# A change to a kernel

A Trainium2 kernel in Tile for eight cores. Each change is traced through the code before it is run; then its result is given, and at the end why.

## The inputs

From the reference program:

~~~python
D_MODEL = 1024
BATCH = 1
SEQ = 512
DEPTH = 1
GRID_W = 64
CTX_LEN = 256
MLA_HEADS = 8
QK_NOPE = 64
QK_ROPE = 32
QK_HEAD = QK_NOPE + QK_ROPE
V_HEAD = 64
Q_LORA = 256
KV_LORA = 128
AXIS_DIM = QK_ROPE // 2
ROPE_BASE = 10000.0
Q_BLOCK = 128
MLA_WIDTH = MLA_HEADS * V_HEAD
GMLP_GROUPS = 8
GMLP_GROUP_DIM = 64
GMLP_WIDTH = GMLP_GROUPS * GMLP_GROUP_DIM
CHUNK = 128
D_MIX = MLA_WIDTH + GMLP_WIDTH
KV_COLS = KV_LORA + QK_ROPE
Q_START = KV_COLS
U_START = KV_COLS + Q_LORA
V_START = U_START + GMLP_WIDTH
IN_COLS = V_START + GMLP_WIDTH
D_FF = 2816
N_MOD = 9
EPS = 1e-6
kernel_name = "hymba_mla_gmlp_macaron_dit_layer"
_drawn_inputs = setup_float32
def setup_float32(seed: int = 0) -> dict:
    key = jax.random.key(0)
    ks = jax.random.split(key, 26)
    f32 = jnp.float32
    def dense(k, shape, fan_in, gain=1.0):
        return jax.random.normal(k, shape, f32) * (gain * fan_in ** -0.5)
    def gain_vec(k, shape):
        return 1.0 + 0.02 * jax.random.normal(k, shape, f32)
    L = DEPTH
    return {
        "x": jax.random.normal(ks[0], (BATCH, SEQ, D_MODEL), f32),
        "c": jax.random.normal(ks[1], (BATCH, D_MODEL), f32),
        "ctx": jax.random.normal(ks[2], (BATCH, CTX_LEN, D_MODEL), f32),
        "c_ctx": jax.random.normal(ks[3], (D_MODEL,), f32),
        "w_ada": dense(ks[4], (L, D_MODEL, N_MOD * D_MODEL), D_MODEL, 0.5),
        "b_ada": 0.02 * jax.random.normal(ks[5], (L, N_MOD * D_MODEL), f32),
        "norm1_w": gain_vec(ks[6], (L, D_MODEL)),
        "ffn1_w1": dense(ks[7], (L, D_MODEL, D_FF), D_MODEL),
        "ffn1_w3": dense(ks[8], (L, D_MODEL, D_FF), D_MODEL),
        "ffn1_w2": dense(ks[9], (L, D_FF, D_MODEL), D_FF),
        "norm2_w": gain_vec(ks[10], (L, D_MODEL)),
        "w_in": dense(ks[11], (L, D_MODEL, IN_COLS), D_MODEL),
        "q_a_norm_w": gain_vec(ks[12], (L, Q_LORA)),
        "w_uq": dense(ks[13], (L, Q_LORA, MLA_HEADS * QK_HEAD), Q_LORA),
        "kv_a_norm_w": gain_vec(ks[14], (L, KV_LORA)),
        "w_ukv": dense(ks[15], (L, KV_LORA, MLA_HEADS * (QK_NOPE + V_HEAD)), KV_LORA),
        "q_norm_w": gain_vec(ks[16], (L, QK_HEAD)),
        "k_norm_w": gain_vec(ks[17], (L, QK_HEAD)),
        "v_norm_w": gain_vec(ks[18], (L, GMLP_GROUPS, GMLP_GROUP_DIM)),
        "w_s": dense(ks[19], (L, GMLP_GROUPS, CHUNK, CHUNK), CHUNK),
        "b_s": gain_vec(ks[20], (L, GMLP_GROUPS, CHUNK)),
        "w_out": dense(ks[21], (L, D_MIX, D_MODEL), D_MIX),
        "norm3_w": gain_vec(ks[22], (L, D_MODEL)),
        "ffn2_w1": dense(ks[23], (L, D_MODEL, D_FF), D_MODEL),
        "ffn2_w3": dense(ks[24], (L, D_MODEL, D_FF), D_MODEL),
        "ffn2_w2": dense(ks[25], (L, D_FF, D_MODEL), D_FF),
    }
def setup_float32(seed=0):
    import zlib
    import numpy as np
    out = dict(_drawn_inputs(seed))
    spreads = {}
    factors = {'ctx': 8.0,
     'c_ctx': 2.791,
     'b_ada': 2.837,
     'norm1_w': 8.0,
     'norm2_w': 8.0,
     'q_a_norm_w': 30.691,
     'w_uq': 2.962,
     'kv_a_norm_w': 35.809,
     'q_norm_w': 26.722,
     'k_norm_w': 30.375,
     'v_norm_w': 34.678,
     'b_s': 34.398,
     'norm3_w': 37.916}
    for name, (base, spread) in spreads.items():
        noise = np.random.default_rng([zlib.crc32(name.encode()), seed]).standard_normal(out[name].shape)
        drawn = base * np.exp(spread * noise) if base else spread * noise
        out[name] = __import__('jax').numpy.asarray(drawn.astype(out[name].dtype))
    for name, factor in factors.items():
        out[name] = (out[name] * factor).astype(out[name].dtype)
    return out
def setup_inputs():
    return {k: jnp.asarray(v).astype(jnp.bfloat16) for k, v in setup_float32(0).items()}
~~~

## The kernel

This version passes the check below.

~~~python
import numpy as np
import concourse.bass as bass
from concourse import mybir
BF = mybir.dt.bfloat16
F32 = mybir.dt.float32
FH = mybir.dt.float16
I32 = mybir.dt.int32
ALU = mybir.AluOpType
ACT = mybir.ActivationFunctionType
X = mybir.AxisListType.X
RG = [list(range(8))]
EPS = 1e-6
GSC = 1.0 / 64
RSS = 10.20185195878799
RSR, RSB, RSC = 2.5264356169986852, -1.675414360244762, 2.767891360046134
CORES = ("core_a", "core_b", "hbm")
def input_shard_spec():
    return {
        "ffn1_w1": (None, None, CORES),
        "ffn1_w3": (None, None, CORES),
        "ffn1_w2": (None, CORES, None),
        "ffn2_w1": (None, None, CORES),
        "ffn2_w3": (None, None, CORES),
        "ffn2_w2": (None, CORES, None),
        "w_uq": (None, None, CORES),
        "w_ukv": (None, None, CORES),
        "w_s": (None, CORES, None, None),
        "b_s": (None, CORES, None),
        "v_norm_w": (None, CORES, None),
    }
def rope_tables():
    rows = np.repeat(np.arange(8, dtype=np.float32), 64)
    cols = np.tile(np.arange(64, dtype=np.float32), 8)
    inv = (10000.0 ** (-np.arange(0, 16, 2, dtype=np.float32) / 16)).astype(np.float32)
    ar, ac = rows[:, None] * inv, cols[:, None] * inv
    ang = np.concatenate([ar, ar, ac, ac], axis=-1)
    sign = np.array(([-1.0] * 8 + [1.0] * 8) * 2, dtype=np.float32)
    cs = np.concatenate([np.cos(ang), np.sin(ang) * sign], axis=-1).astype(np.float32)
    return np.ascontiguousarray(cs.reshape(4, 128, 64).transpose(1, 0, 2))
PERM = [8 + i for i in range(8)] + list(range(8)) + [24 + i for i in range(8)] + [16 + i for i in range(8)]
SWAP = ((0, 8), (8, 0), (16, 24), (24, 16))
MT = [(0, 128), (128, 128), (256, 96)]
F = "fine"
def step(g):
    for v in g:
        if v is not F:
            return
def weave(main, *sides):
    for i, _ in enumerate(main):
        for start, g in sides:
            if i >= start:
                step(g)
def drain(*gens):
    live = list(gens)
    while live:
        live = [g for g in live if next(g, "end") != "end"]
def seq(*gens):
    for g in gens:
        yield from g
def pause(n):
    for _ in range(n):
        yield
def kernel(tc, ins, outs):
    nc = tc.nc
    with tc.manual_schedule(), \
            tc.sbuf_pool(name="sb", bufs=1) as sb, \
            tc.tile_pool(name="wk", bufs=2) as wk, \
            tc.tile_pool(name="dr", bufs=1, space=bass.MemoryType.DRAM) as dr, \
            tc.tile_pool(name="ps", bufs=2, space=bass.MemoryType.PSUM) as ps:
        body(tc, nc, ins, outs[0], sb, wk, dr, ps)
def body(tc, nc, ins, out, sb, wk, dr, ps):
    V, S, T, P, Q = nc.vector, nc.scalar, nc.tensor, nc.gpsimd, nc.sync
    def mk(name, shape, dt=BF):
        return sb.tile(shape, dt, name=name)
    def up_ps():
        return ps.tile([128, 2, 256], F32, tag="up", bufs=3, name="up")
    def dn_ps():
        return ps.tile([128, 512], F32, tag="dn", bufs=2, name="dn")
    def ms_ps(shape, dt=F32):
        return ps.tile(shape, dt, tag="ms", bufs=3, name="ms")
    mall1 = mk("mall1", [128, 8, 2, 2], F32)
    mall2 = mk("mall2", [128, 8, 7, 2], F32)
    rc1 = [mk(f"rc1_{c}", [128, 2, 8, 128], FH) for c in range(3)]
    rc2 = [mk(f"rc2_{c}", [128, 2, 8, 128]) for c in range(2)]
    rc3 = [mk(f"rc3_{c}", [128, 8, 128]) for c in range(4)]
    latA = [mk(f"latA{c}", [128, 2 if c == 0 else 4, 8, 32], FH) for c in range(3)]
    h2A = [mk(f"h2A{c}", [128, 8, 8, 32], FH) for c in range(2)]
    h3A = [mk(f"h3A{c}", [128, 8, 8, 32]) for c in range(2)]
    outS = [mk(f"outS{c}", [128, 1024]) for c in range(4)]
    shared = [mall1, mall2, *rc1, *rc2, *rc3, *latA, *h2A, *h3A, *outS]
    ccm = tc.collective(replica_groups=RG, shared_outs=[t[:] for t in shared], sems=len(shared))
    cc = ccm.__enter__()
    slot = {id(t): s for t, s in zip(shared, cc.sems)}
    def send(t, d, s, **kw):
        return cc.remote_dma_broadcast_einops(d, s, remote_sem=slot[id(t)], **kw)
    def arrive(t, n):
        cc.wait_inc(slot[id(t)], n, acquire=[t[:]])
    A2A = dict(rearrange="R (S p) (c e) -> S (c p) R e", sizes=dict(p=16, e=128))
    cvec = mk("cvec", [16, 128])
    nvec = mk("nvec", [24, 128])
    def ldvec(dst, i, n):
        a = ins[n]
        a = a.rearrange("(o d) -> o d", o=1) if len(a.shape) == 1 else a
        Q.dma_start(out=dst[i * 8:(i + 1) * 8, :], in_=a[0].rearrange("(t p) -> t p", p=128))
    ldvec(cvec, 0, "c")
    ldvec(cvec, 1, "c_ctx")
    tiny = mk("tiny", [1, 2], F32)
    V.memset(tiny[:], 0.0)
    def preload(func):
        S.activation(tiny[:, 1:2], tiny[:, 0:1], func)
    preload(ACT.Silu)
    spid = S.partition_id()
    wada = ins["w_ada"][0].rearrange("(k p) f -> p k f", p=128)
    wa1 = mk("wa1", [128, 8, 256])
    wa2 = wk.tile([128, 8, 896], BF, tag="big", bufs=1, name="wa2")
    S.dma_start(out=wa1[:], in_=wada[:, :, 0:2048].rearrange("p k (r f) -> r p k f", r=8)[bass.ds(spid, 1)].rearrange("r p k f -> (r p) k f"))
    bada1 = mk("bada1", [1, 256])
    bada2 = mk("bada2", [1, 896])
    S.dma_start(out=bada1[:], in_=ins["b_ada"][:, 0:2048].rearrange("o (r f) -> r o f", r=8)[bass.ds(spid, 1)].rearrange("r o f -> (r o) f"))
    identf = mk("identf", [128, 128], F32)
    V.memset(identf[:], 1.0)
    P.affine_select(out=identf[:], in_=identf[:], compare_op=ALU.is_equal, fill=0.0, base=0, pattern=[[-1, 128]], channel_multiplier=1)
    xt = [mk(f"xt{c}", [128, 2, 1024]) for c in range(3)]
    xsrc = [ins["ctx"][0], ins["x"][0][0:256], ins["x"][0][256:512]]
    def ldx(c):
        Q.dma_start(out=xt[c][:], in_=xsrc[c].rearrange("(t p) d -> p t d", p=128))
    ldx(0)
    for i, n in enumerate(["norm1_w", "norm2_w", "norm3_w"]):
        ldvec(nvec, i, n)
    w13 = [(mk("w1_1", [128, 8, 352])[:], mk("w3_1", [128, 8, 352])[:], mk("w2_1", [128, 3, 1024])[:])]
    def ldw(q, f, n):
        w = w13[f - 1][n]
        if n < 2:
            q.dma_start(out=w, in_=ins[f"ffn{f}_w{(1, 3)[n]}"][0].rearrange("(k p) f -> p k f", p=128))
        else:
            w2d = ins[f"ffn{f}_w2"][0]
            q.dma_start(out=w[:, 0:2, :], in_=w2d[0:256].rearrange("(k p) d -> p k d", p=128))
            q.dma_start(out=w[0:96, 2, :], in_=w2d[256:352])
    ldw(Q, 1, 0)
    scr = dr.tile([16, 1], F32, name="scr")
    gates = [0]
    def hold(ap):
        i = gates[0]
        gates[0] += 1
        Q.dma_start(out=scr[i:i + 1, :], in_=ap)
    ident = mk("ident", [128, 128])
    V.tensor_copy(ident[:], identf[:])
    identh = mk("identh", [128, 128], FH)
    V.tensor_copy(identh[:], identf[:])
    ones = mk("ones", [128, 64], FH)
    V.memset(ones[:], 1.0)
    hilo = mk("hilo", [1, 2, 2])
    V.memset(hilo[:, :, 0:1], 1.0)
    V.memset(hilo[:, :, 1:2], 0.0)
    scf = mk("scf", [128, 2, 8], F32)
    sc = mk("sc", [128, 8, 2, 2])
    def rsqrt(xs, shape, tag):
        y, z, u, w = (wk.tile(shape, F32, tag=tag + c, name=tag + c) for c in "yzuw")
        V.tensor_scalar(y[:].bitcast(I32), xs.bitcast(I32), -0.5, float(0x5F3759DF - 2**31), ALU.mult, ALU.add)
        yield F
        if len(shape) == 2:
            for i in range(shape[1]):
                V.scalar_tensor_tensor(z[:, i:i + 1], y[:, i:i + 1], y[:, i:i + 1], xs[:, i:i + 1], ALU.mult, ALU.mult)
        else:
            V.tensor_tensor(z[:], y[:], y[:], ALU.mult)
            yield F
            V.tensor_tensor(z[:], z[:], xs, ALU.mult)
        yield F
        V.scalar_tensor_tensor(u[:], z[:], RSB, z[:], ALU.add, ALU.mult)
        V.scalar_tensor_tensor(w[:], z[:], -RSR, y[:], ALU.add, ALU.mult)
        yield F
        V.scalar_tensor_tensor(y[:], u[:], RSC, w[:], ALU.add, ALU.mult)
        yield F
        return y
    pv = ms_ps([128, 40], BF)
    T.transpose(pv[:, 0:16], cvec[:], ident[0:16, 0:16])
    S.activation(scf[:], pv[:, 0:16].rearrange("p (v t) -> p v t", v=2), ACT.Silu)
    scv = sc[:].rearrange("p t v h -> p v t h")
    V.tensor_copy(scv[:, :, :, 0], scf[:])
    V.tensor_tensor(scv[:, :, :, 1], scf[:], scv[:, :, :, 0], ALU.subtract)
    nw = mk("nw", [128, 3, 8], F32)
    mloc1 = mk("mloc1", [128, 2, 2], F32)
    mloc2 = mk("mloc2", [128, 7, 2], F32)
    def ada(n, w, b, dst, mall):
        pm = ms_ps([128, n, 2, 2])
        for i in range(n):
            for k in range(8):
                T.matmul(pm[:, i], w[:, k, i * 128:(i + 1) * 128], sc[:, k], start=(k == 0), stop=False)
            T.matmul(pm[:, i], b[:, i * 128:(i + 1) * 128], hilo[:], start=False, stop=True)
            if i % 3 == 2:
                yield
        V.tensor_reduce(dst[:], pm[:], X, ALU.add)
        arrive(mall, send(mall, mall[:].rearrange("p r m v -> p r (m v)"), dst[:].rearrange("p m v -> p (m v)"), repeat="R p f -> S p R f"))
        yield
    drain(ada(2, wa1, bada1, mloc1, mall1))
    T.transpose(pv[:, 16:40], nvec[:], ident[0:24, 0:24])
    V.tensor_copy(nw[:], pv[:, 16:40].rearrange("p (m t) -> p m t", m=3))
    A1 = mk("A1", [128, 8, 2], F32)
    B1 = mk("B1", [128, 8, 2], F32)
    def mod(mall, i):
        return mall[:].rearrange("p r m v -> p (r m) v")[:, i * 8:(i + 1) * 8, :]
    def fill(n):
        w = up_ps()
        for _ in range(n):
            T.matmul(w[:, 0, :], identh[:], hT[0][:, 0, :], start=True, stop=True)
    held = []
    hT = [mk(f"hT{c}", [128, 8, 256], FH) for c in range(3)]
    xns = {}
    def pre_sq(ch):
        ss = wk.tile([128, 2], F32, tag="pss", name="pss")
        junk = wk.tile([128, 1024], BF, tag="pjunk", bufs=1, name="pjunk")
        S.activation(junk[:], xt[ch][:, 0, :], ACT.Square, accum_out=ss[:, 0:1])
        if ch == 0:
            junk2 = wk.tile([128, 1024], BF, tag="part", bufs=4, name="junk2")
            V.scalar_tensor_tensor(junk2[:], xt[ch][:, 1, :], 1.0, xt[ch][:, 1, :], ALU.mult, ALU.mult, accum_out=ss[:, 1:2])
        else:
            S.activation(junk[:], xt[ch][:, 1, :], ACT.Square, accum_out=ss[:, 1:2])
        return ss
    def pre_xn(ch, ss):
        m = wk.tile([128, 2], F32, tag="pm", name="pm")
        V.tensor_scalar(m[:], ss[:], RSS / 1024, RSS * EPS, ALU.mult, ALU.add)
        r = yield from rsqrt(m[:], [128, 2], "pn")
        xn = xt[ch][:].bitcast(FH)
        for t in range(2):
            V.tensor_scalar(xn[:, t, :], xt[ch][:, t, :], r[:, t:t + 1], None, ALU.mult)
        return xn
    def pre_tr(xn, q):
        pt = ms_ps([128, 4, 256], FH)
        for c in range(4):
            for t in range(2):
                T.transpose(pt[:, c, t * 128:(t + 1) * 128], xn[:, t, (q * 4 + c) * 128:(q * 4 + c + 1) * 128], identh[:])
        return pt
    def pre_mod(ch, pt, q):
        v = 1 if ch == 0 else 0
        for c in range(4):
            cc_ = q * 4 + c
            if q:
                V.tensor_scalar(hT[ch][:, cc_, :], pt[:, c, :], A1[:, cc_, v:v + 1], B1[:, cc_, v:v + 1], ALU.mult, ALU.add)
            else:
                S.activation(hT[ch][:, cc_, :], pt[:, c, :], ACT.Identity, bias=B1[:, cc_, v:v + 1], scale=A1[:, cc_, v:v + 1])
    def pre(ch):
        ss = pre_sq(ch)
        yield from pause(3)
        xn = yield from pre_xn(ch, ss)
        yield from pause(3)
        for q in range(2):
            pt = pre_tr(xn, q)
            pre_mod(ch, pt, q)
            yield
    def part_out(lhs_list, w_list, dt, pt, n, act=True):
        pd = dn_ps()
        for j, (l, w) in enumerate(zip(lhs_list, w_list)):
            T.matmul(pd[:], l, w[:, n * 512:(n + 1) * 512], start=(j == 0), stop=(j == len(lhs_list) - 1))
        if n == 0 or act:
            S.copy(pt[:, n * 512:(n + 1) * 512], pd[:])
        else:
            V.tensor_copy(pt[:, n * 512:(n + 1) * 512], pd[:])
    def ffn(f, rhs, dst):
        w1, w3, w2 = w13[f - 1]
        dt = FH if f == 1 else BF
        gs = []
        for j, (m0, m) in enumerate(MT):
            pu = up_ps()
            for a, w in ((0, w1), (1, w3)):
                for k in range(8):
                    T.matmul(pu[0:m, a, :], w[:, k, m0:m0 + m], rhs(k), start=(k == 0), stop=(k == 7))
                if a == 0:
                    yield
            s = wk.tile([128, 256], F32, tag="silu", bufs=2, name="silu")
            S.activation(s[0:m, :], pu[0:m, 0, :], ACT.Silu)
            g = wk.tile([128, 256], dt, tag=f"g{j}", bufs=2, name=f"g{j}")
            for t in range(2):
                V.scalar_tensor_tensor(g[0:m, t * 128:(t + 1) * 128].rearrange("m (r p) -> m r p", r=8),
                                       pu[0:m, 1, :].rearrange("m (r t p) -> m t r p", t=2, r=8)[:, t], GSC if f == 1 else 1.0,
                                       s[0:m, :].rearrange("m (r t p) -> m t r p", t=2, r=8)[:, t], ALU.mult, ALU.mult)
            gs.append(g)
            held.append(s)
            yield
        inc = 0
        for t in range(2):
            pt = wk.tile([128, 1024], dt, tag="part", bufs=4, name="part")
            for n in range(2):
                part_out([g[0:m, t * 128:(t + 1) * 128] for g, (_, m) in zip(gs, MT)],
                         [w2[0:m, j, :] for j, (_, m) in enumerate(MT)], dt, pt, n)
                if n == 1:
                    buf, ap, last = dst(t)
                    inc += send(buf, ap, pt[:], **A2A)
                    if last:
                        arrive(buf, inc)
                        inc = 0
                yield
    def ffn1(ch):
        return ffn(1, lambda k: hT[ch][:, k, :], lambda t: (rc1[ch], rc1[ch][:, t], t == 1))
    def ffn2(qc):
        return ffn(2, lambda k: h3A[qc][:, :, k, :], lambda t: (rc3[2 * qc + t], rc3[2 * qc + t][:], True))
    ss0 = pre_sq(0)
    ldw(S, 1, 1)
    hold(mloc1[0:1, 0, 0:1])
    spq = Q.partition_id()
    ldx(1)
    ldw(Q, 1, 2)
    Q.dma_start(out=wa2[:], in_=wada[:, :, 2048:9216].rearrange("p k (r f) -> r p k f", r=8)[bass.ds(spq, 1)].rearrange("r p k f -> (r p) k f"))
    Q.dma_start(out=bada2[:], in_=ins["b_ada"][:, 2048:9216].rearrange("o (r f) -> r o f", r=8)[bass.ds(spq, 1)].rearrange("r o f -> (r o) f"))
    ldx(2)
    xres = mk("xres", [128, 6, 128])
    for j in range(6):
        v = (ins["ctx"][0] if j < 2 else ins["x"][0]).rearrange("(h r t p) (c e) -> h t r c p e", r=8, p=16, t=2, e=128)
        v = v[0 if j < 2 else j // 2 - 1, j % 2]
        Q.dma_start(out=xres[:, j, :], in_=v[bass.ds(spq, 1)].rearrange("r c p e -> (r c) p e"))
    bmt = nc.inline_tensor(np.kron(np.ones((8, 8), np.float32), np.eye(16, dtype=np.float32)), name="bmt")
    Bm = mk("Bm", [128, 128], F32)
    Q.dma_start(out=Bm[:], in_=bmt[:])
    xn0 = xt[0][:].bitcast(FH)
    drain(pre_xn(0, ss0))
    pts = [pre_tr(xn0, q) for q in range(2)]
    V.scalar_tensor_tensor(A1[:], mod(mall1, 1), 1.0, nw[:, 0, :].unsqueeze(2).to_broadcast([128, 8, 2]), ALU.add, ALU.mult)
    V.tensor_copy(B1[:], mod(mall1, 0))
    for q in range(2):
        pre_mod(0, pts[q], q)
    pr1, ada2 = pre(1), ada(7, wa2, bada2, mloc2, mall2)
    weave(ffn1(0), (0, pr1), (7, ada2))
    drain(pr1)
    hold(held[2][0:1, 0:1])
    win = ins["w_in"][0].rearrange("(k p) f -> p k f", p=128)
    wlat = mk("wlat", [128, 8, 416])
    Q.dma_start(out=wlat[:], in_=win[:, :, 0:416])
    wukv = mk("wukv", [128, 128])
    Q.dma_start(out=wukv[:], in_=ins["w_ukv"][0])
    wuq = mk("wuq", [128, 2, 96])
    Q.dma_start(out=wuq[:], in_=ins["w_uq"][0].rearrange("(k p) f -> p k f", p=128))
    nrm = mk("nrm", [128, 3])
    Q.dma_start(out=nrm[:, 0:1], in_=ins["kv_a_norm_w"].rearrange("o p -> p o"))
    Q.dma_start(out=nrm[:, 1:3], in_=ins["q_a_norm_w"].rearrange("o (k p) -> p (o k)", p=128))
    qkn = mk("qkn", [96, 2])
    Q.dma_start(out=qkn[:, 0:1], in_=ins["q_norm_w"].rearrange("o p -> p o"))
    Q.dma_start(out=qkn[:, 1:2], in_=ins["k_norm_w"].rearrange("o p -> p o"))
    qkw = mk("qkw", [128, 2, 32])
    Q.dma_start(out=qkw[:, 0, :], in_=ins["q_norm_w"][0:1, 64:96].to_broadcast([128, 32]))
    Q.dma_start(out=qkw[:, 1, :], in_=ins["k_norm_w"][0:1, 64:96].to_broadcast([128, 32]))
    ipn = np.zeros((32, 64), np.float32)
    ipn[np.arange(32), np.arange(32)] = 1
    ipn[np.array(PERM), 32 + np.arange(32)] = 1
    ipt = nc.inline_tensor(ipn, name="ipt")
    ipf = mk("ipf", [32, 64], F32)
    Q.dma_start(out=ipf[:], in_=ipt[:])
    cst = nc.inline_tensor(rope_tables(), name="ropetab")
    cs = mk("cs", [128, 4, 64], F32)
    Q.dma_start(out=cs[:], in_=cst[:])
    wuv = mk("wuv", [128, 8, 2, 64])
    win_uv = win[:, :, 416:1440].rearrange("p k (a r e) -> r p k a e", a=2, e=64)
    for a in range(2):
        Q.dma_start(out=wuv[:, :, a, :], in_=win_uv[bass.ds(spq, 1), :, :, a, :].rearrange("r p k e -> (r p) k e"))
    wv = mk("wv", [128, 64])
    Q.dma_start(out=wv[:], in_=ins["v_norm_w"][0].to_broadcast([128, 64]))
    bs = mk("bs", [128, 1])
    Q.dma_start(out=bs[:], in_=ins["b_s"][0].rearrange("o p -> p o"))
    wsn = mk("wsn", [128, 128])
    Q.dma_start(out=wsn[:], in_=ins["w_s"][0, 0])
    wo = mk("wo", [128, 1024])
    wod = ins["w_out"][0].rearrange("(a r e) d -> r a e d", a=2, e=64)
    for a in range(2):
        Q.dma_start(out=wo[a * 64:(a + 1) * 64, :], in_=wod[bass.ds(spq, 1), a].rearrange("r e d -> (r e) d"))
    MN = ["G1c", "A2c", "B2c", "G1x", "A2x", "B2x", "G5", "A3", "B3", "G8"]
    MG = mk("MG", [128, 12, 128], F32)
    CM = mk("CM", [128, 12, 8], F32)
    def mods2():
        for i, (kind, m, v, a) in enumerate([("g", 0, 1, 0.5 / GSC), ("a", 2, 1, 1), ("b", 1, 1, 1.0), ("g", 0, 0, 0.5 / GSC), ("a", 2, 0, 1), ("b", 1, 0, 1.0),
                                             ("g", 3, 0, 1.0), ("a", 5, 0, 2), ("b", 4, 0, 1.0), ("g", 6, 0, 0.5)]):
            src = mod(mall2, m)[:, :, v]
            if kind == "a":
                P.tensor_scalar(CM[:, i, :], src, 1.0, None, ALU.add)
                P.tensor_tensor(CM[:, i, :], CM[:, i, :], nw[:, a, :], ALU.mult)
            else:
                P.tensor_scalar(CM[:, i, :], src, a, None, ALU.mult)
        yield
        for b, n in enumerate((4, 4, 2)):
            rep = wk.tile([128, 4, 8, 16], F32, tag="part", bufs=4, name="rep")
            P.tensor_copy(rep[:, 0:n].rearrange("e i c p -> e (i c) p"), CM[:, 4 * b:4 * b + n, :].rearrange("e i c -> e (i c)").unsqueeze(2).to_broadcast([128, 8 * n, 16]))
            yield
            pg = ms_ps([128, 4, 128])
            for i in range(n):
                T.matmul(pg[:, i, :], rep[:, i].rearrange("e c p -> e (c p)"), identf[:], start=True, stop=True)
            S.copy(MG[:, 4 * b:4 * b + n, :], pg[:, 0:n, :])
        yield
    def M(n):
        return MG[:, MN.index(n), :]
    def bc2(n):
        return M(n).unsqueeze(1).to_broadcast([128, 2, 128])
    lats = [mk(f"lat{c}", [128, 2 if c == 0 else 4, 32], FH) for c in range(3)]
    x1 = [mk(f"x1_{c}", [128, 2, 128], F32) for c in range(3)]
    x2 = [mk(f"x2_{c}", [128, 2, 128], F32) for c in range(2)]
    h2 = [mk(f"h2_{c}", [128, 8, 32], FH) for c in range(3)]
    h3 = [mk(f"h3_{c}", [128, 8, 32]) for c in range(2)]
    def reduce8(recv, idt):
        pr = ms_ps([128, 2, 128])
        for r in range(8):
            T.matmul(pr[:], idt[:], recv[:, :, r, :], start=(r == 0), stop=(r == 7))
        return pr
    def norm_T(x, A, B, dst, dt, idt, fills=False):
        ss = wk.tile([128, 2], F32, tag="ss", name="ss")
        junk = wk.tile([128, 128], BF, tag="junk", name="junk")
        for t in range(2):
            S.activation(junk[:], x[:, t, :], ACT.Square, accum_out=ss[:, t:t + 1])
        xa = wk.tile([128, 2, 128], F32, tag="xa", name="xa")
        V.tensor_tensor(xa[:], x, bc2(A), ALU.mult)
        yield from pause(2)
        if fills:
            fill(8)
        pst = ms_ps([128, 2])
        T.matmul(pst[:], Bm[:], ss[:], start=True, stop=True)
        if fills:
            fill(9)
        m = wk.tile([128, 2], F32, tag="m", name="m")
        V.tensor_scalar(m[:], pst[:], RSS / 1024, RSS * EPS, ALU.mult, ALU.add)
        yield F
        r = yield from rsqrt(m[:], [128, 2], "rn")
        hn = wk.tile([128, 2, 128], dt, tag="hn", name="hn")
        for t in range(2):
            V.scalar_tensor_tensor(hn[:, t, :], xa[:, t, :], r[:, t:t + 1], M(B), ALU.mult, ALU.add)
        yield from pause(2)
        pt = ms_ps([128, 2, 8, 16], dt)
        for t in range(2):
            T.transpose(pt[:, t].rearrange("e c p -> e (c p)"), hn[:, t, :], idt[:])
        if fills:
            fill(3)
        S.copy(dst.rearrange("e c (t p) -> e t c p", t=2), pt[:])
        yield
    def owner1(ch):
        v = "c" if ch == 0 else "x"
        pr = reduce8(rc1[ch], identh)
        V.tensor_tensor(x1[ch][:], pr[:], bc2("G1" + v), ALU.mult)
        yield F
        V.tensor_tensor(x1[ch][:], x1[ch][:], xres[:, 2 * ch:2 * ch + 2, :], ALU.add)
        yield F
        yield from norm_T(x1[ch][:], "A2" + v, "B2" + v, h2[ch][:], FH, identh, fills=ch == 2)
        ms = [(0, 128)] + ([] if ch == 0 else [(160, 128), (288, 128)]) + [(128, 32)]
        pl = ms_ps([128, 4, 32])
        for i, (o, m) in enumerate(ms):
            for k in range(8):
                T.matmul(pl[0:m, i, :], wlat[:, k, o:o + m], h2[ch][:, k, :], start=(k == 0), stop=(k == 7))
        n = len(ms)
        V.tensor_copy(lats[ch][:, 0:n - 1, :], pl[:, 0:n - 1, :])
        V.tensor_copy(lats[ch][0:32, n - 1, :], pl[0:32, n - 1, :])
        arrive(latA[ch], send(latA[ch], latA[ch][:], lats[ch][:], repeat="R e m p -> S e m R p"))
        if ch:
            arrive(h2A[ch - 1], send(h2A[ch - 1], h2A[ch - 1][:], h2[ch][:], repeat="R e c p -> S e c R p"))
        yield
    for l in lats:
        P.memset(l[:], 0.0)
    ow0 = seq(ada2, pause(2), mods2(), owner1(0))
    pr2 = pre(2)
    weave(ffn1(1), (0, ow0), (0, pr2))
    drain(pr2)
    ip = mk("ip", [32, 64], FH)
    nrmf = mk("nrmf", [128, 3], F32)
    wukvn = mk("wukvn", [128, 128], FH)
    wuqn = mk("wuqn", [128, 2, 128], FH)
    qk96 = mk("qk96", [96, 2], F32)
    TQ = mk("TQ", [128, 4, 64], F32)
    TK = mk("TK", [128, 4, 64], F32)
    wvf = mk("wvf", [128, 64], F32)
    bsf = mk("bsf", [128, 1], F32)
    wsT = mk("wsT", [128, 128])
    kT = mk("kT", [97, 768], FH)
    qT = mk("qT", [97, 512], FH)
    vaug = mk("vaug", [128, 6, 65])
    mixT = mk("mixT", [128, 512])
    negm = mk("negm", [128, 4, 97])
    sgp = mk("sgp", [128, 4, 128])
    def small():
        P.memset(kT[96:97, :], 1.0)
        P.memset(vaug[:], 1.0)
        P.memset(negm[:], 0.0)
        P.tensor_copy(ip[:], ipf[:])
        P.tensor_copy(nrmf[:], nrm[:])
        P.tensor_scalar(wukvn[:], wukv[:], nrmf[:, 0:1], None, ALU.mult)
        P.memset(qk96[:], 1.0)
        P.tensor_copy(qk96[0:64, :], qkn[0:64, :])
        P.tensor_scalar(qk96[:, 0:1], qk96[:, 0:1], float(96 ** -0.5), None, ALU.mult)
        yield
        for k in range(2):
            P.tensor_scalar(wuqn[:, k, 0:96], wuq[:, k, :], nrmf[:, k + 1:k + 2], None, ALU.mult)
        for (d, s) in SWAP:
            P.tensor_copy(wuqn[:, :, 96 + d:104 + d], wuqn[:, :, 64 + s:72 + s])
        for i, tb in ((1, TK), (0, TQ)):
            wp = mk(f"wp{i}", [128, 64], F32)
            P.tensor_copy(wp[:, 0:32], qkw[:, i, :])
            for (d, s) in SWAP:
                P.tensor_copy(wp[:, 32 + d:40 + d], qkw[:, i, s:s + 8])
            P.tensor_tensor(tb[:], cs[:], wp[:].unsqueeze(1).to_broadcast([128, 4, 64]), ALU.mult)
        yield
        P.tensor_copy(wvf[:], wv[:])
        P.tensor_copy(bsf[:], bs[:])
        pw = ms_ps([128, 128], BF)
        T.transpose(pw[:], wsn[:], ident[:])
        S.copy(wsT[:], pw[:])
        yield
    def head(ch):
        q = ch > 0
        nm = 4 if q else 2
        la = latA[ch][:].rearrange("e m r p -> e m (r p)")
        sq = wk.tile([128, 3, 256], BF, tag="sqL", name="sqL")
        S.activation(sq[:, 0:nm - 1, :], la[:, 0:nm - 1, :], ACT.Square)
        pk = ms_ps([128, 512])
        kv = pk[:, 0:256].rearrange("p (t f) -> p t f", t=2)
        pe = pk[:, 256:384].rearrange("p (t f) -> p t f", t=2)
        st = pk[:, 384:388].rearrange("p (j t) -> p j t", t=2)
        if q:
            pq = ms_ps([128, 512])
            qq = pq[:, 0:256].rearrange("p (t f) -> p t f", t=2)
        for t in range(2):
            sl = slice(t * 128, t * 128 + 128)
            T.matmul(kv[:, t, :], la[:, 0, sl], wukvn[:], start=True, stop=True)
            T.matmul(pe[:, t, :], la[0:32, nm - 1, sl], ip[:], start=True, stop=True)
            if q:
                for k in range(2):
                    T.matmul(qq[:, t, :], la[:, 1 + k, sl], wuqn[:, k, :], start=(k == 0), stop=(k == 1))
        for t in range(2):
            sl = slice(t * 128, t * 128 + 128)
            T.matmul(st[:, 0, t:t + 1], sq[:, 0, sl], ones[:, 0:1], start=True, stop=True)
            if q:
                for k in range(2):
                    T.matmul(st[:, 1, t:t + 1], sq[:, 1 + k, sl], ones[:, 0:1], start=(k == 0), stop=(k == 1))
        s2 = wk.tile([128, 2, 192], F32, tag="s2", name="s2")
        S.activation(s2[:, :, 0:64], kv[:, :, 0:64], ACT.Square)
        S.activation(s2[:, :, 64:96], pe[:, :, 0:32], ACT.Square)
        if q:
            S.activation(s2[:, :, 96:192], qq[:, :, 0:96], ACT.Square)
        kt = wk.tile([128, 2, 96], FH, tag="kt", name="kt")
        t1 = wk.tile([128, 2, 64], F32, tag="t1", name="t1")
        if q:
            V.tensor_tensor(t1[:], pe, TK[:, 2 * (ch - 1):2 * ch, :], ALU.mult)
            qt = wk.tile([128, 2, 96], FH, tag="qt", name="qt")
            t2 = wk.tile([128, 2, 64], F32, tag="t2", name="t2")
            V.tensor_tensor(t2[:], qq[:, :, 64:128], TQ[:, 2 * (ch - 1):2 * ch, :], ALU.mult)
            V.tensor_tensor(t1[:, :, 0:32], t1[:, :, 0:32], t1[:, :, 32:64], ALU.add)
            V.tensor_tensor(t2[:, :, 0:32], t2[:, :, 0:32], t2[:, :, 32:64], ALU.add)
        else:
            V.tensor_tensor(t1[:, :, 0:32], pe[:, :, 0:32], qkw[:, 1, :].unsqueeze(1).to_broadcast([128, 2, 32]), ALU.mult)
        yield F
        n = 4 if q else 3
        sm = wk.tile([128, 3, 2], F32, tag="sm", name="sm")
        XX = wk.tile([128, 4, 2], F32, tag="XX", name="XX")
        e = wk.tile([128, 6, 2], F32, tag="XE", name="XE")
        V.tensor_scalar(XX[:, 2, :], st[:, 0, :], RSS / 128, RSS * EPS, ALU.mult, ALU.add)
        V.tensor_scalar(e[:, 0, :], st[:, 0, :], RSS / 128 / 96, RSS * EPS / 96, ALU.mult, ALU.add)
        V.tensor_reduce(sm[:, 0, :], s2[:, :, 0:64], X, ALU.add)
        V.reciprocal(e[:, 1, :], e[:, 0, :])
        V.tensor_reduce(sm[:, 1, :], s2[:, :, 64:96], X, ALU.add)
        if q:
            V.tensor_scalar(e[:, 3, :], st[:, 1, :], RSS * EPS / 256, RSS * EPS * EPS, ALU.mult, ALU.add)
            V.tensor_reduce(sm[:, 2, :], s2[:, :, 96:192], X, ALU.add)
        V.scalar_tensor_tensor(e[:, 2, :], sm[:, 1, :], 96 * EPS, e[:, 0, :], ALU.add, ALU.mult)
        V.tensor_tensor(e[:, 4, :], sm[:, 0, :], e[:, 1, :], ALU.mult)
        V.tensor_scalar(e[:, 5, :], sm[:, 1, :], RSS / 96, RSS * EPS, ALU.mult, ALU.add)
        yield F
        V.scalar_tensor_tensor(XX[:, 0, :], sm[:, 0, :], RSS / 96, e[:, 2, :], ALU.mult, ALU.add)
        V.scalar_tensor_tensor(XX[:, 1, :], e[:, 4, :], (RSS / 96) ** 2, e[:, 5, :], ALU.mult, ALU.add)
        if q:
            V.scalar_tensor_tensor(XX[:, 3, :], sm[:, 2, :], RSS / 96, e[:, 3, :], ALU.mult, ALU.add)
        yield
        Y = yield from rsqrt(XX[:, 0:n, :], [128, n, 2], f"rh{n}")
        def sc2(i, w):
            return Y[:, i, :].unsqueeze(2).to_broadcast([128, 2, w])
        V.tensor_tensor(kt[:, :, 0:64], kv[:, :, 0:64], sc2(0, 64), ALU.mult)
        yield F
        V.tensor_tensor(kt[:, :, 64:96], t1[:, :, 0:32], sc2(1, 32), ALU.mult)
        yield F
        if q:
            V.tensor_tensor(qt[:, :, 0:64], qq[:, :, 0:64], sc2(3, 64), ALU.mult)
            yield F
            V.tensor_tensor(qt[:, :, 64:96], t2[:, :, 0:32], sc2(3, 32), ALU.mult)
        yield from pause(2)
        pT = ms_ps([96, 2, 128], FH)
        for t in range(2):
            T.transpose(pT[:, t, :], kt[:, t, :], identh[:])
        S.activation(kT[0:96, ch * 256:(ch + 1) * 256], pT[:].rearrange("p t f -> p (t f)"), ACT.Copy, scale=qk96[:, 1:2])
        if q:
            pT2 = ms_ps([96, 2, 128], FH)
            for t in range(2):
                T.transpose(pT2[:, t, :], qt[:, t, :], identh[:])
            V.tensor_scalar(qT[0:96, (ch - 1) * 256:ch * 256], pT2[:].rearrange("p t f -> p (t f)"), qk96[:, 0:1], None, ALU.mult)
        V.tensor_tensor(vaug[:, 2 * ch:2 * ch + 2, 0:64], kv[:, :, 64:128], sc2(2, 64), ALU.mult)
        yield
    def gmlp(qc):
        ha = h2A[qc][:].rearrange("e c r p -> e c (r p)")
        pu = dn_ps()
        uv = pu[:, 0:256].rearrange("p (t f) -> p t f", t=2)
        for t in range(2):
            for k in range(8):
                T.matmul(uv[:, t, :], ha[:, k, t * 128:t * 128 + 128], wuv[:, k, :, :].rearrange("p a e -> p (a e)"), start=(k == 0), stop=(k == 7))
        ge = wk.tile([128, 2, 128], F32, tag="ge", name="ge")
        S.activation(ge[:], uv, ACT.Gelu_apprx_tanh)
        s2 = wk.tile([128, 2, 64], F32, tag="gs2", name="gs2")
        S.activation(s2[:], ge[:, :, 64:128], ACT.Square)
        yield
        sm = wk.tile([128, 2], F32, tag="gsm", name="gsm")
        V.tensor_reduce(sm[:], s2[:], X, ALU.add)
        yield F
        V.tensor_scalar(sm[:], sm[:], RSS / 64, RSS * EPS, ALU.mult, ALU.add)
        yield F
        r = yield from rsqrt(sm[:], [128, 2], "rg")
        vn = wk.tile([128, 2, 64], BF, tag="vn", name="vn")
        for t in range(2):
            V.scalar_tensor_tensor(vn[:, t, :], ge[:, t, 64:128], r[:, t:t + 1], wvf[:], ALU.mult, ALU.mult)
        yield
        sp = pu[:, 256:384].rearrange("p (t f) -> p t f", t=2)
        for t in range(2):
            T.matmul(sp[:, t, :], wsT[:], vn[:, t, :], start=True, stop=True)
        for t in range(2):
            V.scalar_tensor_tensor(sgp[:, 2 * qc + t, 64:128], sp[:, t, :], bsf[:], ge[:, t, 0:64], ALU.add, ALU.mult)
        yield
    def ffn2_loads():
        big = wk.tile([128, 8704], BF, tag="big", bufs=1, name="big2")
        w13.append((big[:, 0:2816].rearrange("p (k f) -> p k f", k=8), big[:, 2816:5632].rearrange("p (k f) -> p k f", k=8),
                    big[:, 5632:8704].rearrange("p (k f) -> p k f", k=3)))
        for n in range(3):
            ldw(Q, 2, n)
            yield
    hold(x1[0][0:1, 0, 0:1])
    sm0, ow1 = seq(ow0, small(), pause(1), head(0)), owner1(1)
    weave(ffn1(2), (0, sm0), (3, ow1))
    drain(sm0, ow1)
    hold(x1[1][0:1, 0, 0:1])
    drain(ffn2_loads())
    preload(ACT.Gelu_apprx_tanh)
    h1g, g0g = head(1), gmlp(0)
    step(h1g)
    drain(owner1(2), h1g)
    mxs = wk.tile([128, 4, 2], F32, tag="mxs", bufs=1, name="mxs")
    def scores_old(qc, t):
        i = 2 * qc + t
        p1 = dn_ps()
        T.matmul(p1[:], qT[0:96, i * 128:(i + 1) * 128], kT[0:96, 0:512], start=True, stop=True)
        V.tensor_reduce(mxs[:, i, 0:1], p1[:], X, ALU.max)
    def scores_new(qc):
        p2 = up_ps()
        for t in range(2):
            i = 2 * qc + t
            T.matmul(p2[:, t, :], qT[0:96, i * 128:(i + 1) * 128], kT[0:96, 512:768], start=True, stop=True)
        V.tensor_reduce(mxs[:, 2 * qc:2 * qc + 2, 1], p2[:], X, ALU.max)
        V.tensor_reduce(negm[:, 2 * qc:2 * qc + 2, 96:97], mxs[:, 2 * qc:2 * qc + 2, :], X, ALU.max, negate=True)
    def put_max(qc):
        pm = ms_ps([97, 2, 128])
        for t in range(2):
            T.matmul(pm[:, t, :], negm[:, 2 * qc + t, :], ident[:], start=True, stop=True)
        S.copy(qT[96:97, qc * 256:(qc + 1) * 256], pm[96:97].rearrange("p t f -> p (t f)"))
    pTs = [wk.tile([128, 6, 256], BF, tag="pT", name="pT") for _ in range(2)]
    def expo(qc):
        qs = slice(qc * 256, (qc + 1) * 256)
        for j in range(3):
            pp = up_ps()
            for a in range(2):
                k = 2 * j + a
                T.matmul(pp[:, a, :], kT[:, k * 128:(k + 1) * 128], qT[:, qs], start=True, stop=True)
            S.activation(pTs[qc][:, 2 * j:2 * j + 2, :], pp[:], ACT.Exp)
    def values(qc):
        qs = slice(qc * 256, (qc + 1) * 256)
        po = ms_ps([128, 2, 65])
        for t in range(2):
            for k in range(6):
                T.matmul(po[:, t, :], pTs[qc][:, k, t * 128:(t + 1) * 128], vaug[:, k, :], start=(k == 0), stop=(k == 5))
        rs = wk.tile([128, 2], F32, tag="rs", name="rs")
        V.reciprocal(rs[:], po[:, :, 64])
        for t in range(2):
            V.tensor_scalar(sgp[:, 2 * qc + t, 0:64], po[:, t, 0:64], rs[:, t:t + 1], None, ALU.mult)
        fill(4)
        pm = ms_ps([128, 2, 128], BF)
        for t in range(2):
            T.transpose(pm[:, t, :], sgp[:, 2 * qc + t, :], ident[:])
        V.tensor_copy(mixT[:, qs].rearrange("m (t r p) -> m r t p", t=2, r=8), pm[:].rearrange("m a (r t p) -> m (a r) t p", r=4, t=2))
        fill(2)
    def project(qc):
        inc = 0
        for t in range(2):
            pt = wk.tile([128, 1024], BF, tag="part", bufs=4, name="part")
            for n in range(2):
                part_out([mixT[:, (2 * qc + t) * 128:(2 * qc + t + 1) * 128]], [wo[:]], BF, pt, n, act=False)
            inc += send(rc2[qc], rc2[qc][:, t], pt[:], **A2A)
        arrive(rc2[qc], inc)
    def owner2(qc):
        pr = reduce8(rc2[qc], ident)
        V.tensor_tensor(x2[qc][:], pr[:], bc2("G5"), ALU.mult)
        yield F
        V.tensor_tensor(x2[qc][:], x2[qc][:], x1[qc + 1][:], ALU.add)
        yield from norm_T(x2[qc][:], "A3", "B3", h3[qc][:], BF, ident, fills=qc == 0)
        arrive(h3A[qc], send(h3A[qc], h3A[qc][:].rearrange("e r c p -> e r (c p)"), h3[qc][:].rearrange("e c p -> e (c p)"), repeat="R p f -> S p R f"))
        yield
    for t in range(2):
        scores_old(0, t)
    drain(g0g)
    h2g, g1g = head(2), gmlp(1)
    next(h2g)
    next(g1g)
    preload(ACT.Exp)
    fill(8)
    drain(h2g)
    scores_new(0)
    scores_old(1, 0)
    put_max(0)
    scores_old(1, 1)
    scores_new(1)
    expo(0)
    put_max(1)
    expo(1)
    values(0)
    drain(g1g)
    project(0)
    values(1)
    project(1)
    preload(ACT.Silu)
    def owner3(i):
        qc, t = i // 2, i % 2
        pr = ms_ps([128, 128])
        for r in range(8):
            T.matmul(pr[:], ident[:], rc3[i][:, r, :], start=(r == 0), stop=(r == 7))
        o = wk.tile([128, 128], F32, tag="o", name="o")
        V.tensor_tensor(o[:], pr[:], M("G8"), ALU.mult)
        ob = wk.tile([128, 128], BF, tag="ob", name="ob")
        V.tensor_tensor(ob[:], o[:], x2[qc][:, t, :], ALU.add)
        arrive(outS[i], send(outS[i], outS[i][:].rearrange("q (c e) -> q c e", c=8), ob[:], repeat="R (c p) e -> S (R p) c e", sizes=dict(p=16, e=128)))
        ov = out[0].rearrange("(h r t p) d -> h t r p d", r=8, t=2, p=16)[qc, t]
        Q.dma_start(out=ov, in_=outS[i][:])
        yield
    drain(owner2(0), owner2(1))
    drain(ffn2(0))
    ow3 = seq(owner3(0), owner3(1))
    weave(ffn2(1), (4, ow3))
    drain(ow3)
    drain(owner3(2))
    drain(owner3(3))
    ccm.__exit__(None, None, None)
~~~

## The check

Each version is built for the chip and then run in the instruction-level simulator with its race detector on. The run must end, and the outputs must be finite and agree with the reference within bounds. A version can fail by a data race, a semaphore race, a deadlock, NaN or inf, wrong values, a read of memory that it has not written, or a refusal by the build. The simulator fills memory that was never written with NaN and refuses most reads of bytes that still belong to an earlier tile. Tile gives a tile its slot at its first write; tiles of one tag take their slots in the order in which the code first writes them, while other ready work may be reordered; a deadlock over slots is found when the kernel is built. The race detector takes semaphore waits and drains, with what follows from them, as order. Queue order serves between TensorE's matmuls and transposes, except in the row-tile case below; on another engine it does not order a compute instruction's write after an earlier compute instruction's read, whatever the distance. It also counts as data races, when nothing orders them, two engines on one PSUM bank and 32-partition quadrant, reads included; two matmuls from different row tiles of one tiling mode into one bank and quadrant; and two Pool instructions in which different Q7 cores both read or both write the same 16 partitions, the cores being counted from each operand's start partition. A wait on an engine's compute instruction covers its earlier compute instructions. Most reads of SBUF or PSUM bytes last written under another tensor's name are refused, padding included.

## Change 1, to the kernel above

~~~diff
--- before.py
+++ after.py
@@ -360,6 +360,13 @@
     wod = ins["w_out"][0].rearrange("(a r e) d -> r a e d", a=2, e=64)
     for a in range(2):
         Q.dma_start(out=wo[a * 64:(a + 1) * 64, :], in_=wod[bass.ds(spq, 1), a].rearrange("r e d -> (r e) d"))
+    def ffn2_loads():
+        hold(CM[0:1, 0, 0:1])
+        big = wk.tile([128, 8704], BF, tag="big", bufs=1, name="big2")
+        w13.append((big[:, 0:2816].rearrange("p (k f) -> p k f", k=8), big[:, 2816:5632].rearrange("p (k f) -> p k f", k=8),
+                    big[:, 5632:8704].rearrange("p (k f) -> p k f", k=3)))
+        for n in range(3):
+            ldw(Q, 2, n)
     MN = ["G1c", "A2c", "B2c", "G1x", "A2x", "B2x", "G5", "A3", "B3", "G8"]
     MG = mk("MG", [128, 12, 128], F32)
     CM = mk("CM", [128, 12, 8], F32)
@@ -372,6 +379,7 @@
                 P.tensor_tensor(CM[:, i, :], CM[:, i, :], nw[:, a, :], ALU.mult)
             else:
                 P.tensor_scalar(CM[:, i, :], src, a, None, ALU.mult)
+        ffn2_loads()
         yield
         for b, n in enumerate((4, 4, 2)):
             rep = wk.tile([128, 4, 8, 16], F32, tag="part", bufs=4, name="rep")
@@ -442,6 +450,8 @@
         V.tensor_copy(lats[ch][:, 0:n - 1, :], pl[:, 0:n - 1, :])
         V.tensor_copy(lats[ch][0:32, n - 1, :], pl[0:32, n - 1, :])
         arrive(latA[ch], send(latA[ch], latA[ch][:], lats[ch][:], repeat="R e m p -> S e m R p"))
+        if ch == 1:
+            yield
         if ch:
             arrive(h2A[ch - 1], send(h2A[ch - 1], h2A[ch - 1][:], h2[ch][:], repeat="R e c p -> S e c R p"))
         yield
@@ -610,23 +620,15 @@
         for t in range(2):
             V.scalar_tensor_tensor(sgp[:, 2 * qc + t, 64:128], sp[:, t, :], bsf[:], ge[:, t, 0:64], ALU.add, ALU.mult)
         yield
-    def ffn2_loads():
-        big = wk.tile([128, 8704], BF, tag="big", bufs=1, name="big2")
-        w13.append((big[:, 0:2816].rearrange("p (k f) -> p k f", k=8), big[:, 2816:5632].rearrange("p (k f) -> p k f", k=8),
-                    big[:, 5632:8704].rearrange("p (k f) -> p k f", k=3)))
-        for n in range(3):
-            ldw(Q, 2, n)
-            yield
-    hold(x1[0][0:1, 0, 0:1])
-    sm0, ow1 = seq(ow0, small(), pause(1), head(0)), owner1(1)
+    sm0, ow1 = seq(ow0, small()), owner1(1)
     weave(ffn1(2), (0, sm0), (3, ow1))
-    drain(sm0, ow1)
-    hold(x1[1][0:1, 0, 0:1])
-    drain(ffn2_loads())
+    drain(sm0)
+    drain(ow1)
+    drain(head(0))
+    h1g, g0g, g1g, o2g = head(1), gmlp(0), gmlp(1), owner1(2)
+    step(h1g)
     preload(ACT.Gelu_apprx_tanh)
-    h1g, g0g = head(1), gmlp(0)
-    step(h1g)
-    drain(owner1(2), h1g)
+    drain(o2g, h1g)
     mxs = wk.tile([128, 4, 2], F32, tag="mxs", bufs=1, name="mxs")
     def scores_old(qc, t):
         i = 2 * qc + t
@@ -644,18 +646,20 @@
         pm = ms_ps([97, 2, 128])
         for t in range(2):
             T.matmul(pm[:, t, :], negm[:, 2 * qc + t, :], ident[:], start=True, stop=True)
-        S.copy(qT[96:97, qc * 256:(qc + 1) * 256], pm[96:97].rearrange("p t f -> p (t f)"))
+        dst, src = qT[96:97, qc * 256:(qc + 1) * 256], pm[96:97].rearrange("p t f -> p (t f)")
+        if qc == 0:
+            S.copy(dst, src)
+        else:
+            V.tensor_copy(dst, src)
     pTs = [wk.tile([128, 6, 256], BF, tag="pT", name="pT") for _ in range(2)]
-    def expo(qc):
+    def expo(qc, j):
         qs = slice(qc * 256, (qc + 1) * 256)
-        for j in range(3):
-            pp = up_ps()
-            for a in range(2):
-                k = 2 * j + a
-                T.matmul(pp[:, a, :], kT[:, k * 128:(k + 1) * 128], qT[:, qs], start=True, stop=True)
-            S.activation(pTs[qc][:, 2 * j:2 * j + 2, :], pp[:], ACT.Exp)
+        pp = up_ps()
+        for a in range(2):
+            k = 2 * j + a
+            T.matmul(pp[:, a, :], kT[:, k * 128:(k + 1) * 128], qT[:, qs], start=True, stop=True)
+        S.activation(pTs[qc][:, 2 * j:2 * j + 2, :], pp[:], ACT.Exp)
     def values(qc):
-        qs = slice(qc * 256, (qc + 1) * 256)
         po = ms_ps([128, 2, 65])
         for t in range(2):
             for k in range(6):
@@ -664,7 +668,8 @@
         V.reciprocal(rs[:], po[:, :, 64])
         for t in range(2):
             V.tensor_scalar(sgp[:, 2 * qc + t, 0:64], po[:, t, 0:64], rs[:, t:t + 1], None, ALU.mult)
-        fill(4)
+    def finish(qc):
+        qs = slice(qc * 256, (qc + 1) * 256)
         pm = ms_ps([128, 2, 128], BF)
         for t in range(2):
             T.transpose(pm[:, t, :], sgp[:, 2 * qc + t, :], ident[:])
@@ -688,25 +693,32 @@
         yield
     for t in range(2):
         scores_old(0, t)
-    drain(g0g)
-    h2g, g1g = head(2), gmlp(1)
+    h2g = head(2)
+    next(g0g)
+    fill(6)
     next(h2g)
     next(g1g)
     preload(ACT.Exp)
-    fill(8)
-    drain(h2g)
+    fill(4)
+    drain(h2g, g0g)
     scores_new(0)
     scores_old(1, 0)
     put_max(0)
+    expo(0, 0)
     scores_old(1, 1)
+    expo(0, 1)
     scores_new(1)
-    expo(0)
+    expo(0, 2)
     put_max(1)
-    expo(1)
+    expo(1, 0)
+    drain(g1g)
     values(0)
-    drain(g1g)
+    expo(1, 1)
+    expo(1, 2)
+    finish(0)
     project(0)
     values(1)
+    finish(1)
     project(1)
     preload(ACT.Silu)
     def owner3(i):
~~~

### Trace

1. The diff, hunk by hunk.
- `ffn2_loads` moves earlier. It becomes a plain function that starts with `hold(CM[0:1, 0, 0:1])` and then issues the Q loads into `big2` (tag `big`, bufs=1, shared with `wa2`).
- `mods2` calls it after the CM loop.
- `owner1(1)` gains a `yield` between its `latA[1]` and `h2A[0]` sends.
- The old `ffn2_loads` and the holds on `x1[0]`, `x1[1]` go. `head(0)` leaves `sm0` and runs alone after `drain(ow1)`. `o2g` and `g1g` are created early, and `step(h1g)` precedes the Gelu preload.
- `put_max(1)` copies PSUM to `qT[96:97]` on VectorE. `expo` takes `j`.
- `values` is split into `values` and `finish`, and `fill(4)` goes.
- The tail interleaves `g0g`, `g1g`, `h2g`, scores, expo and values. Tags touched include dn (2), ms (3), up (3), and ge, gs2, gsm, rg*, vn (2 each).

2. Names in the moved function. `CM` is assigned in `body` after the `def` but before any call, because `mods2` first runs inside `weave(ffn1(1), (0, ow0), ...)`. `w13.append` runs once there, and `w13[1]` is read only by `ffn2(0)` and `ffn2(1)` at the end. `hold` now uses scr rows 0 (`mloc1`), 1 (`held[2]`) and 2 (`CM`), out of 16. CM and scr are both F32. Names and indices are sound.

3. Can `big2` overwrite `wa2` while `ada2` still needs it? `ffn` yields 2 × 3 + 4 = 10 times, so i runs 0 to 9. `ada2` starts at i=7 in `ffn1(0)` and yields after i=2, after i=5 and at its end, which takes trips 7, 8 and 9. All matmuls reading `w[:, k, ...]` are therefore coded before the next weave. In `ffn1(1)`, trip 0 exhausts `ada2` and takes the first pause, trip 1 the second pause, trip 2 the CM loop and the loads. The first write of `big2` thus comes after the last `wa2` read in code, and Tile makes that write wait for the slot's release. The release depends on earlier work only (`wa2`'s load and the `ada2` matmuls, with what they need), so no cycle forms.

4. Can Q block something the CM gate depends on? The hold waits for GpSimd's CM, which waits for `mall2`, sent by `ada2` earlier in code on every core. Q's loads of `wlat`, `wuq`, `wo` and the rest are coded before that weave, so none queues behind the hold. Nothing later rewrites CM. The removed holds wrote only scr, which nobody reads, so no data dependence is lost. Bytes of `big2` that are never loaded are `w2[96:128, 2]`; `ffn` uses `w2[0:m, j]` with m=96 for j=2, so they are never read. The slot keeps its 17408 bytes per partition, so no space is added.

5. The extra yield in `owner1(1)`. With `ow1` starting at i=3, trip 3 reaches the first pause of `norm_T`, trip 5 the rsqrt and hn, trip 7 the transpose, trip 8 `latA[1]`, trip 9 `h2A[0]`. Could the intervening `rc1[2]` send confuse a count? `slot` gives each shared tile its own semaphore, and `inc` is local to each generator, so counts are not mixed. All cores run the same order. `pl` was already copied into `lats` before the yield, so no ms slot is held over it. `drain(ow1)` completes the arrival of `h2A[0]` before `gmlp(0)`.

6. Does `head(0)` still find its operands? `sm0` trips 0–2 finish `owner1(0)` (the `latA[0]` arrival), and trips 3–5 run `small`, writing `wukvn`, `ip`, `qk96`, `kT[96]`, `TK` and `vaug`. `drain(sm0)` closes anything left, and `head(0)` follows. `head(1)` needs `latA[1]`, which arrived in `ow1`. `head(0)`'s kT columns 0:256 are ready before `scores_old(0, t)`.

7. ms slots during `drain(o2g, h1g)`. `head(1)` holds `pk` and `pq`, two of three. `owner1(2)` takes `pr`, `pst`, `pt`, `pl` one at a time, and each is read before its yield. `pT` takes the third slot when free, and `pT2` follows once `pq`'s last reader (`qt`) has run. The one-at-a-time uses always have a reader issued already, so none waits on a later instruction; this interleaving is also the one the earlier version had.

8. dn slots, the likeliest new deadlock. `scores_old(0, 0)` and `(0, 1)` take both slots, each released by its `tensor_reduce`. `next(g0g)` takes one `pu` and holds it; `next(g1g)` takes the other and holds it. Does anything ask for a third before `g0g` ends? Between them stand `fill` (up), `next(h2g)` (ms) and `drain(h2g, g0g)`, in which the remainder of `head(2)` uses ms only. `g0g` finishes there, reading `sp` into `sgp`, and its slot returns. `scores_old(1, 0)` then `(1, 1)` share that slot in turn. `drain(g1g)` frees the second before `project`. No cycle.

9. SBUF tags with two gmlps alive. `ge` is held by both across yields: two tiles, bufs=2. `gs2` is likewise two. `gsm`, the rg tiles and `vn` of `g0g` are finished before those of `g1g` start. No third `ge` exists. `h2A[1]` is read by `next(g1g)` only after `drain(o2g, h1g)` took its arrival; early creation of the generator runs no code.

10. `put_max(1)` on VectorE. The source is `pm[96:97]`, fp32 in PSUM; the destination `qT[96:97, 256:512]` is fp16 in SBUF. VectorE may read PSUM, and the narrow-write rule in the Trainium skill's "PSUM — Partial Sum Buffer" concerns writes into PSUM, not this one. Both sides start at partition 96, and the one input is in PSUM, so the two-SBUF-input hang does not apply. The matmul writing `pm` precedes the copy by data dependence, and `pm` has its own bank. `scores_new(1)` wrote `negm[:, 2:4]` after both `scores_old(1, t)` and before `put_max(1)`.

11. Expo order. `expo(0, 0..2)` reads qT columns 0:256 including row 96 from `put_max(0)`, and kT up to column 768, complete after `drain(h2g, g0g)`. `expo(1, 0)` follows `put_max(1)`. Each `pp` is read by one Exp, and up has three slots, with `scores_new(1)`'s `p2` read by two reduces or fewer. `pTs[0]` is first written before `pTs[1]`, matching the creation order of tag `pT`. `values(0)` comes after all three `expo(0, j)`; `expo(1, 1)` and `(1, 2)` precede `values(1)`. TensorE at `expo(1, 0)` waits for a VectorE copy that depends only on earlier matmuls, so engine orders do not cross.

12. `values`/`finish`. `qs` is used only by the `mixT` line, which has moved along with its definition. `sgp[0:2, 64:128]` comes from `g0g`, `sgp[2:4, 64:128]` from `g1g`, both drained before `finish(0)`; columns 0:64 come from `values`. `project(0)` reads `mixT` 0:256 after `finish(0)`, and `project(1)` follows `finish(1)`. `po` is read before `pm` is needed. Removing `fill(4)` loses no data, since fill tiles have no reader. `fill(6)` reads `hT[0]`, which lives in the bufs=1 pool under its own name.

13. Activation order. The Square of `head(1)` now precedes the Gelu preload, and the second Gelu precedes the Exp preload. The preloads write only `tiny[:, 1:2]`, which nobody reads. The Trainium skill's "ScalarE: Activation LUTs" says the compiler back end puts a load before any activation that needs one, so only time could change.

14. Weighing. No added access lacks an earlier writer, no pool tag reaches a demand beyond its bufs with a later release, and the arithmetic is unchanged except for which engine copies one row. The riskiest new access is the first write of `big2` inside `mods2`, closed by `seq(ada2, pause(2), mods2(), ...)`; next is the pair of held dn tiles, closed by `drain(h2g, g0g)` before `scores_old(1, 0)`. The forecast is that it passes.

Verdict before the run: it passes the check (chance of passing: 91 in 100).

### Result

The version passed the check.

## Why change 1 passed

A near version read memory that it had not written, or went out of bounds:

~~~text
concourse.bass_interp.WorkerFailure: Worker process crashed during simulation: 1 (exit code 1), 2 (exit code 1), 3 (exit code 1), 4 (exit code 1), 5 (exit code 1), 6 (exit code 1), 7 (exit code 1), 8 (exit code 1)
Worker 1 raised RuntimeError: Attempt to read data for sbuf tensor mxs_1196 (id: 205) accessed memory that's partially uninitialized
(The other workers' errors are in this exception's `raised`, and on stderr.)
~~~

From that version to this one:

~~~diff
--- before.py
+++ after.py
@@ -706,7 +706,7 @@
     put_max(0)
     expo(0, 0)
-    scores_new(1)
     scores_old(1, 1)
     expo(0, 1)
+    scores_new(1)
     expo(0, 2)
     put_max(1)
~~~

A place easily broken, as the near version shows, is the order of score reductions around `scores_new`. `mxs` is `[128, 4, 2]`, and its four `[:, i, 0:1]` columns are written one at a time by `scores_old(qc, t)` with i = 2·qc + t. `scores_new(qc)` writes `mxs[:, 2 * qc:2 * qc + 2, 1]` for both t and at once reduces the whole `mxs[:, 2 * qc:2 * qc + 2, :]` into `negm`.

So both `scores_old(qc, 0)` and `scores_old(qc, 1)` must stand before `scores_new(qc)` in the code. Tile tracks a read against writes already traced; a write traced later is no producer for it.

Here `scores_old(1, 1)` precedes `expo(0, 1)` and `scores_new(1)`, so `mxs[:, 3, 0:1]` is written when rows 2 and 3 are reduced. For qc = 0 the loop `scores_old(0, t)` comes first.

The near version put `scores_new(1)` ahead of `scores_old(1, 1)`. Its reduce then read `mxs[:, 3, 0]` before any write, and the message names `mxs_1196` as "partially uninitialized": three of the four elements per partition were there. The rule, that a VectorE reduction may not read never-written memory, comes from the check and the message. The Exp, `put_max` and PSUM parts of the interleaving do not bear on it.

On a chip. No chip run of this version is shown, and a pass in the simulator leaves that open.

The trace in hindsight. The forecast was right. The deciding order, both `scores_old(1, t)` before the qc = 1 reduction, appears only as half a sentence in step 10: `scores_new(1)` wrote `negm[:, 2:4]` "after both `scores_old(1, t)`". `mxs` itself is never named, and step 14 ranks `big2` and the held dn tiles above it.

Step 7 holds: in both versions `step(h1g)` comes before the `drain` of the same pair in the same order. Only Gelu's preload moved, from before `step(h1g)` to after it, and it takes no ms slot.

Step 2 is wrong that only `ffn2` reads `w13[1]`: `ldw(Q, 2, n)` also looks up `w13[f - 1][n]`, right after the append, so the conclusion stands. Step 5 credits `drain(ow1)` with the arrival of `h2A[0]`, but by its own count that arrival is coded at trip 9, and the drain only ends the generator.

The pass settles the `big2` slot and dn-slot doubts.

To carry over. When calls that fill slices of a small statistics tile are interleaved with other work, check that every slice a whole-range reduction reads is written earlier in the code, for each index value.
